# A change to a kernel

A Trainium2 kernel in Tile. Each change is traced through the code before it is run; then its result is given, and at the end why.

## The inputs

From the reference program:

~~~python
D_MODEL = 1024
BATCH = 1
SEQ = 1024
DEPTH = 2
N_MIXERS = 2
PLE_DIM = 256
CONV_DIM = D_MODEL
CONV_WIDTH = 31
HEAD_DIM = 64
HEADS_PER_GROUP = 8
DILATION_GROUPS = ((128, 1), (512, 4), (2048, 16))
N_GROUPS = len(DILATION_GROUPS)
QKV_DIM = N_GROUPS * HEADS_PER_GROUP * HEAD_DIM
ATTN_OUT_DIM = HEADS_PER_GROUP * HEAD_DIM
BLOCK = 128
ROPE_THETA = 500000.0
ROT_DIM = HEAD_DIM // 4
EPS = 1e-6
NEG_INF = -1e30
N_CONV_LAYERS = (DEPTH + 1) // 2
N_ATTN_LAYERS = DEPTH // 2
OUT_SCALE = (2.0 * DEPTH) ** -0.5
PLE_SCALE = 0.5
DEPTH_2 = 1
GRID_W = 64
NA_HEADS = 8
NA_HEAD_DIM = 64
NA_WIDTH = NA_HEADS * NA_HEAD_DIM
NA_ROWS = 8
NA_COLS = 16
RET_HEADS = 4
RET_QK_DIM = 64
RET_V_DIM = 2 * RET_QK_DIM
RET_QK_WIDTH = RET_HEADS * RET_QK_DIM
RET_V_WIDTH = RET_HEADS * RET_V_DIM
RET_CHUNK = 128
ROPE_BASE = 10000.0
MIX_WIDTH = NA_WIDTH + RET_V_WIDTH
IN_WIDTH = 3 * NA_WIDTH + 2 * RET_QK_WIDTH + 2 * RET_V_WIDTH
D_FF = 4 * D_MODEL
NEG = -1e30
F32 = jnp.float32
def setup_inputs(seed=0):
    out = dict(first_inputs(seed))
    for name, value in second_inputs(seed + 1).items():
        if name != "x":
            out[name + "_2"] = value
    return out
def setup_inputs(seed=0):
    import zlib
    import numpy as np
    out = dict(_drawn_inputs(seed))
    spreads = {}
    factors = {'norm_g': 8.0,
     'conv_dw_b': 6.37,
     'conv_ln_g': 8.0,
     'conv_ln_b': 8.0,
     'attn_q_norm': 8.0,
     'attn_k_norm': 8.0,
     'ple_norm_g': 64.0,
     'na_rpb_2': 200.0,
     'ret_norm_gain_2': 51.17,
     'norm_mix_2': 10.303,
     'norm_mlp_2': 51.744,
     'norm_final_2': 19.182}
    for name, (base, spread) in spreads.items():
        noise = np.random.default_rng([zlib.crc32(name.encode()), seed]).standard_normal(out[name].shape)
        drawn = base * np.exp(spread * noise) if base else spread * noise
        out[name] = __import__('jax').numpy.asarray(drawn.astype(out[name].dtype))
    for name, factor in factors.items():
        out[name] = (out[name] * factor).astype(out[name].dtype)
    return out
~~~

## The kernel

This version passes the check below. Parts that the changes do not touch are left out, as marked.

~~~python
import math
from contextlib import ExitStack
import numpy as np
import concourse.bass as bass
import concourse.tile as tile
from concourse import mybir
from concourse.masks import make_identity
F32 = mybir.dt.float32
FR = mybir.dt.float32r
BF = mybir.dt.bfloat16
I32 = mybir.dt.int32
AF = mybir.ActivationFunctionType
ALU = mybir.AluOpType
AX = mybir.AxisListType
PSUM = bass.MemoryType.PSUM
P = 128
S = 1024
D = 1024
KT = D // P
NT = S // P
EPS = 1e-6
NEG = -1e30
TAPS = 31
PAD = TAPS - 1
POOL_TAPS = (12, 12, 12, 12, 12, 12, 12, 11)
W_SIZE = 1024
W_PAIRS = 5
V_LG, V_LB, V_DB, N_VEC = range(4)
G_N0, G_P0, G_N1, G_P1, G_MIX, G_MLP, G_FIN = range(7)
class Kern:
    def __init__(self, tc, A):
        self.tc, self.nc, self.A = tc, tc.nc, A
        self.uid = 0
        self.dma_rr = 0
    def nm(self, s):
        self.uid += 1
        return f"{s}_{self.uid}"
    def pool(self, ctx, name, side=None, space=None, bufs=1):
        kw = dict(name=name, bufs=bufs, reuse_waits="tile")
        if side is not None:
            kw["side"] = side
        if space is not None:
            kw["space"] = space
        return ctx.enter_context(self.tc.tile_pool(**kw))
    def t(self, pool, shape, dt, tag, bufs=1):
        return pool.tile(shape, dt, tag=tag, name=self.nm(tag), bufs=bufs)
    def split(self, hi, lo, src, hi_eng="act", lo_eng="dve"):
        nc = self.nc
        if hi_eng == "act":
            nc.scalar.activation(hi, src, AF.Copy)
        elif hi_eng == "dve":
            nc.vector.tensor_copy(hi, src)
        else:
            nc.gpsimd.tensor_copy(hi, src)
        eng = nc.vector if lo_eng == "dve" else nc.gpsimd
        eng.tensor_tensor(out=lo, in0=src, in1=hi.bitcast(F32), op=ALU.subtract)
    def mm(self, *shape):
        return self.t(self.psm, list(shape) or [P, 512], F32, "mm", 2)
    def tr(self, *shape):
        return self.t(self.psm, list(shape) or [P, 4, P], F32, "tr", 2)
    def split_ps(self, hi, lo, src, scale=1.0):
        self.nc.scalar.activation(hi, src, AF.Copy, scale=scale)
        if scale == 1.0:
            self.nc.vector.tensor_tensor(out=lo, in0=src, in1=hi.bitcast(F32), op=ALU.subtract)
        else:
            self.nc.vector.scalar_tensor_tensor(out=lo, in0=src, scalar=scale, in1=hi.bitcast(F32),
                                                op0=ALU.mult, op1=ALU.subtract)
    def wpieces(self, src, kt, n, hi_eng="act", lo_eng="dve"):
        nc = self.nc
        per = W_SIZE // n
        got = []
        for k0 in range(0, kt, per):
            kk = min(per, kt - k0)
            st = self.t(self.wpool, [P, W_SIZE], F32, "ws", 2)
            nc.sync.dma_start(st[:, : kk * n], src[:, k0 * n : (k0 + kk) * n])
            pool, bufs = self.wpool, W_PAIRS
            if self.w_turn >= W_PAIRS:
                pool, bufs = self.wmore, self.n_more
            self.w_turn = (self.w_turn + 1) % (W_PAIRS + self.n_more)
            hi = self.t(pool, [P, W_SIZE], FR, "wh", bufs)
            lo = self.t(pool, [P, W_SIZE], FR, "wl", bufs)
            self.split(hi[:, : kk * n], lo[:, : kk * n], st[:, : kk * n], hi_eng, lo_eng)
            for k in range(kk):
                got.append((hi[:, k * n : (k + 1) * n], lo[:, k * n : (k + 1) * n]))
        return got
    def mm3(self, out, stat, mov, first, last):
        nc = self.nc
        (sh, sl), (mh, ml) = stat, mov
        nc.tensor.matmul(out, sh, mh, start=first, stop=False)
        nc.tensor.matmul(out, sh, ml, start=False, stop=False)
        nc.tensor.matmul(out, sl, mh, start=False, stop=last)
    def more_weights(self, ctx, n):
        self.n_more, self.w_turn = n, 0
        self.wmore = self.pool(ctx, self.nm("wmore"), side="left") if n else None
    def rstd(self, pool, ssq, n, width, tag="rstd"):
        nc = self.nc
        r = self.t(pool, [P, n], F32, tag, 4)
        nc.gpsimd.tensor_scalar(out=r, in0=ssq, scalar1=1.0 / width, scalar2=EPS, op0=ALU.mult, op1=ALU.add)
        nc.gpsimd.tensor_tensor(out=r, in0=r, in1=self.mhalf[:, :n], op=ALU.pow)
        return r
    def gain(self, pool, n, bufs=2):
        g = self.t(pool, [P, D], F32, "gain", bufs)
        self.nc.scalar.dma_start(g, self.A["gains"][n : n + 1, :].to_broadcast([P, D]))
        return g
    def normed(self, pool, x, gain, junk=None, bufs=2):
        nc = self.nc
        junk = self.t(*(junk or (pool, [P, D], BF, "junk", 1)))
        ssq = self.t(pool, [P, 1], F32, "ssq", 4)
        nc.scalar.activation(junk, x, AF.Square, accum_out=ssq)
        r = self.rstd(pool, ssq, 1, D, "rx")
        h = self.t(pool, [P, D], F32, "h", bufs)
        nc.vector.scalar_tensor_tensor(out=h, in0=x, scalar=r, in1=gain, op0=ALU.mult, op1=ALU.mult)
        return h
    def turn(self, h, hi, lo):
        nc = self.nc
        kt = h.shape[1] // P
        for k0 in range(0, kt, 4):
            kk = min(4, kt - k0)
            pt = self.tr()
            for k in range(kk):
                nc.tensor.transpose(pt[:, k, :], h[:, (k0 + k) * P : (k0 + k + 1) * P], self.ident)
            self.split_ps(hi(k0, kk), lo(k0, kk), pt[:, :kk, :])
    def full_dst(self, T, i):
        def g(k, kk):
            return T[:, k, i * P : (i + 1) * P] if kk == 1 else T[:, k : k + kk, i * P : (i + 1) * P]
        return g
    def tile_dst(self, T):
        def g(k, kk):
            return T[:, k, :] if kk == 1 else T[:, k : k + kk, :]
        return g
    def newH(self):
        return (self.t(self.hpool, [P, KT, S], FR, "Hh"), self.t(self.hpool, [P, KT, S], FR, "Hl"))
    def norm_into(self, pool, x, H, i, gain, junk=None):
        h = self.normed(pool, x, gain, junk)
        self.turn(h, self.full_dst(H[0], i), self.full_dst(H[1], i))
    def setup(self, ctx):
        nc, A = self.nc, self.A
        c = self.pool(ctx, "const", side="left")
        self.cpool = c
        self.ident = self.t(c, [P, P], F32, "ident")
        make_identity(nc, self.ident)
        self.vec = self.t(c, [P, N_VEC * 8], F32, "vec")
        nc.sync.dma_start(self.vec, A["vec"])
        self.wpool = self.pool(ctx, "w", side="left")
        self.hpool = self.pool(ctx, "H", side="right")
        self.psm = self.pool(ctx, "psm", space=PSUM)
        self.mhalf = self.t(c, [P, 16], F32, "mhalf")
        nc.gpsimd.memset(self.mhalf, -0.5)
def ple_proj(K, l, pp, pl):
    nc, A = K.nc, K.A
    w = [K.wpieces(A["ple_w_proj"][l, n], 2, 512) for n in range(2)]
    for i in range(NT):
        pi = K.t(pl, [P, 256], F32, "p", 2)
        nc.sync.dma_start(pi, A["p"][l, i * P : (i + 1) * P, :])
        ph = K.t(pl, [P, 2, P], FR, "ph", 2)
        pq = K.t(pl, [P, 2, P], FR, "pq", 2)
        K.turn(pi, K.tile_dst(ph), K.tile_dst(pq))
        for n in range(2):
            out = K.mm()
            for k in range(2):
                K.mm3(out, (ph[:, k, :], pq[:, k, :]), w[n][k], k == 0, k == 1)
            o = K.t(pl, [P, 512], F32, "sig", 3)
            nc.scalar.activation(o, out, AF.Copy)
            nc.sync.dma_start(pp[l][i * P : (i + 1) * P, n * 512 : (n + 1) * 512], o)
def layer0_segment(K, x_in, x1, x2, pp, zt, sg):
    with ExitStack() as ctx:
        K.more_weights(ctx, 3)
        pl = K.pool(ctx, "l0", side="right")
        ps = K.pool(ctx, "ps0", space=PSUM)
        conv_part(K, x_in, zt, sg, pp, pl, ps)
        return conv_out_part(K, x_in, zt, sg, pp, x1, x2, pl, ps)
def conv_part(K, x_in, zt, sg, pp, pl, ps):
    nc, A = K.nc, K.A
    H = K.newH()
    gn = K.gain(pl, G_N0)
    for i in range(NT):
        xi = K.t(pl, [P, D], F32, "x", 3)
# ... lines 178 to 181 left out
    def chan_gemm(w, n):
        out = K.mm()
        for k in range(KT):
            c = slice(n * 512, (n + 1) * 512)
            K.mm3(out, w[k], (H[0][:, k, c], H[1][:, k, c]), k == 0, k == KT - 1)
        return out
# ... lines 188 to 224 left out
    def gate(m):
        w = K.wpieces(A["conv_w_in"][16 + m], KT, P)
        for n in range(2):
            pg = chan_gemm(w, n)
            g = K.t(pl, [P, 512], F32, "sig", 3)
            nc.scalar.activation(g, pg, AF.Silu)
            nc.sync.dma_start(sg[m][:, n * 512 : (n + 1) * 512], g)
    todo = [(ab, m) for m in range(8)] + [(gate, m) for m in range(8)] + [(lambda l: ple_proj(K, l, pp, pl), 0)]
    lead = {0: 3, 1: 4, 2: 5, 3: 7, 4: 9, 5: 11, 6: 13, 7: 16}
    n = 0
    for m in range(8):
        while n < lead[m]:
            todo[n][0](todo[n][1])
            n += 1
        conv(m)
    for f, a in todo[n:]:
        f(a)
class TokPhase:
    def __init__(self, K, w_src, kt, prep, done, pl, tags=("ah", "al")):
        self.K, self.w_src, self.kt, self.prep_f, self.done = K, w_src, kt, prep, done
        self.pl, self.tags = pl, tags
        self.act, self.w = {}, None
    def load(self):
        if self.w is None:
            self.w = [self.K.wpieces(self.w_src[n], self.kt, 512) for n in range(2)]
    def prep(self, i):
        K = self.K
        hi, lo = [K.t(self.pl, [P, self.kt, P], FR, t, 2 if self.tags[0] != self.tags[1] else 4) for t in self.tags]
        self.act[i] = (hi, lo, self.prep_f(i, hi, lo))
    def gemm(self, i, n):
        K = self.K
        self.load()
        hi, lo, more = self.act[i]
        out = K.mm()
        for k in range(self.kt):
            K.mm3(out, (hi[:, k, :], lo[:, k, :]), self.w[n][k], k == 0, k == self.kt - 1)
        if n == 1:
            self.act.pop(i)
        self.done(i, n, out, more)
def run_tok(phases, fill=None):
    seq = [(p, i) for p in phases for i in range(NT)]
    ready = 0
    def prep(upto):
        nonlocal ready
        while ready < min(len(seq), upto):
            q, j = seq[ready]
            q.prep(j)
            ready += 1
    prep(2)
    if fill is not None:
        fill()
    for m, (p, i) in enumerate(seq):
        if i == 0:
            p.load()
        if i == NT - 2 and p is not phases[-1]:
            prep(m + 2)
            p.gemm(i, 0)
            p.gemm(i + 1, 0)
            p.gemm(i, 1)
            prep(m + 3)
            p.gemm(i + 1, 1)
            prep(m + 4)
        elif i != NT - 1 or p is phases[-1]:
            prep(m + 3)
            p.gemm(i, 0)
            p.gemm(i, 1)
def ple_phase(K, l, x1, x2, pp, gcol, pl, sh=None, **kw):
    nc, A = K.nc, K.A
    gp, gn = K.gain(pl, G_P0 if l == 0 else G_P1), K.gain(pl, gcol)
    junk = (sh, [P, D], BF, "h", 2) if sh else None
    def prep(i, hi, lo):
        xi = K.t(pl, [P, D], F32, "x", 3)
        nc.sync.dma_start(xi, x1[i * P : (i + 1) * P, :])
        h = K.normed(pl, xi, gp, junk)
        K.turn(h, K.tile_dst(hi), K.tile_dst(lo))
        return xi
    def done(i, n, out, more):
        xi, c = more, slice(n * 512, (n + 1) * 512)
        if n == 0:
            ppi[i] = K.t(sh, [P, D], F32, "x", 2) if sh else K.t(pl, [P, D], F32, "pp", 2)
            nc.sync.dma_start(ppi[i], pp[l][i * P : (i + 1) * P, :])
        s = K.t(sh or pl, [P, 512], F32, "sig", 3)
        nc.scalar.activation(s, out, AF.Sigmoid)
        nc.gpsimd.tensor_tensor(out=s, in0=s, in1=ppi[i][:, c], op=ALU.mult)
        nc.vector.tensor_tensor(out=xi[:, c], in0=xi[:, c], in1=s, op=ALU.add)
        if n == 0:
            return
        nc.sync.dma_start(x2[i * P : (i + 1) * P, :], xi)
        if i == 0:
            ph.H = K.newH()
        K.norm_into(pl, xi, ph.H, i, gn, junk)
    ppi = {}
    ph = TokPhase(K, A["ple_w_gate"][l], KT, prep, done, pl, **kw)
    return ph
class Residual:
    def __init__(self, K, x_old, x_new, pl, bufs=3):
        self.K, self.x_old, self.x_new, self.pl, self.bufs = K, x_old, x_new, pl, bufs
        self.x = {}
    def __call__(self, i, n, out):
        K, nc, t, c = self.K, self.K.nc, slice(i * P, (i + 1) * P), slice(n * 512, (n + 1) * 512)
        if n == 0:
            self.x[i] = K.t(self.pl, [P, D], F32, "x", self.bufs)
            nc.sync.dma_start(self.x[i], self.x_old[t, :])
        xi = self.x[i]
        nc.vector.tensor_tensor(out=xi[:, c], in0=out, in1=xi[:, c], op=ALU.add)
        if n == 0:
            return None
        nc.sync.dma_start(self.x_new[t, :], xi)
        return self.x.pop(i)
def conv_out_part(K, x_in, zt, sg, pp, x1, x2, pl, ps):
    nc, A = K.nc, K.A
    def prep(i, hi, lo):
        z = K.t(pl, [P, KT, P], F32, "h", 2)
        g = K.t(pl, [P, KT, P], F32, "pp", 2)
        c = slice(i * P, (i + 1) * P)
        nc.sync.dma_start(z, zt.rearrange("m p t -> p m t")[:, :, c])
        nc.sync.dma_start(g, sg.rearrange("m p t -> p m t")[:, :, c])
        pt = K.t(ps, [P, KT, P], F32, "acc", 2)
        for m in range(KT):
            nc.tensor.transpose(pt[:, m, :], z[:, m, :], K.ident)
        st = K.t(pl, [P, 2, 6], F32, "st", 2)
        for n in range(2):
            nc.vector.bn_stats(st[:, n, :], pt[:, 4 * n : 4 * n + 4, :].rearrange("p a b -> p (a b)"))
        mv = K.t(pl, [P, 2], F32, "mv", 2)
        nc.vector.bn_aggr(mv, st.rearrange("p a b -> p (a b)"))
        r = K.rstd(pl, mv[:, 1:2], 1, 1.0, "rln")
        zn = K.t(pl, [P, KT, P], F32, "h", 2)
        nc.vector.tensor_scalar(out=zn, in0=pt, scalar1=mv[:, 0:1], scalar2=r,
                                op0=ALU.subtract, op1=ALU.mult)
        t = K.t(pl, [P, KT, P], F32, "x", 3)
        for k0 in range(0, KT, 4):
            pb = K.tr()
            for k in range(4):
                nc.tensor.transpose(pb[:, k, :], zn[:, k0 + k, :], K.ident)
            for k in range(4):
                m = k0 + k
                nc.scalar.activation(t[:, m, :], pb[:, k, :], AF.Silu,
                                     scale=K.vec[:, V_LG * 8 + m : V_LG * 8 + m + 1],
                                     bias=K.vec[:, V_LB * 8 + m : V_LB * 8 + m + 1])
        nc.vector.tensor_tensor(out=t, in0=t, in1=g, op=ALU.mult)
        K.split(hi, lo, t)
    add = Residual(K, x_in, x1, pl)
    def done(i, n, out, more):
        add(i, n, out)
    def fill():
        ple_proj(K, 1, pp, pl)
    a = TokPhase(K, A["conv_w_out"], KT, prep, done, pl, tags=("y", "y"))
    b = ple_phase(K, 0, x1, x2, pp, G_N1, pl, tags=("y", "y"))
    run_tok([a, b], fill=fill)
    return b.H
DIL = (1, 4, 16)
ROT = 16
INV_FREQ = [float(v) for v in (np.float32(1.0) / np.power(np.float32(500000.0), np.arange(0, 16, 2, dtype=np.float32) / np.float32(16)))]
TWO_PI = 2.0 * math.pi
RND = 12582912.0
def two_pi_parts():
    a = np.float32(6.28125)
    b = np.float32(np.frombuffer((np.array([TWO_PI - float(a)], np.float32).view(np.uint32) & np.uint32(0xFFFFF000)).tobytes(), np.float32)[0])
    c = np.float32(TWO_PI - float(a) - float(b))
    return float(a), float(b), float(c)
def rope_tables(K, pl, sh):
    nc, A = K.nc, K.A
# ... lines 387 to 390 left out
    nc.vector.tensor_copy(pf, pi)
    ang = K.t(sh, [P, 8, 24], F32, "sig", 3)
    for f in range(8):
        nc.vector.tensor_scalar(out=ang[:, f, :], in0=pf, scalar1=INV_FREQ[f], scalar2=None, op0=ALU.mult)
# ... lines 395 to 412 left out
    gn = K.t(pl, [P, 2, 64], F32, "qkg")
    nc.sync.dma_start(gn, A["qk_gain"])
    TC = K.t(pl, [P, 24, 2, 16], F32, "TC")
    TS = K.t(pl, [P, 24, 2, 16], F32, "TS")
# ... lines 417 to 426 left out
def attn_segment(K, H, y_dram, sh):
    nc, tc, A = K.nc, K.tc, K.A
# ... lines 429 to 431 left out
    with ExitStack() as ctx:
        K.more_weights(ctx, 3)
        pl = K.pool(ctx, "attn", side="right")
        ps = K.pool(ctx, "ps2", space=PSUM)
# ... lines 436 to 440 left out
        gn, TC, TS = rope_tables(K, pl, sh)
        KRh = K.t(pl, [P, 2, 4, P], FR, "KRh")
        KRl = K.t(pl, [P, 2, 4, P], FR, "KRl")
        def tokens(g, s):
            if g == 2:
                return slice(s, S, 8)
            if g == 1:
                return slice(s // 2 + 512 * (s % 2), 512 * (s % 2 + 1), 4)
            return slice(s * P, (s + 1) * P)
        def stat(g, s):
            return lambda k: (H[0][:, k, tokens(g, s)], H[1][:, k, tokens(g, s)])
        def stage_a(c, g, hh, s, w):
# ... lines 453 to 468 left out
            V = K.t(pl, [P, 4, P], FR, "V", 4)
# ... lines 470 to 489 left out
        def stage_b(c, g, hh, s, cur, prev):
# ... lines 491 to 504 left out
            if g == last[hh]:
                G = K.t(sh, [P, D], F32, "x", 2)[:, : 3 * 264].rearrange("p (n d) -> p n d", n=3)
# ... lines 507 to 564 left out
        steps = [(g, hh, s) for g, hh in passes for s in range(NT)]
        ws = {}
        def weights(g, hh):
            if (g, hh) not in ws:
                ws.clear()
                a = A["attn_w_qkv"][g * 2 + hh]
                ws[(g, hh)] = K.wpieces(a[:, : KT * 512], KT, 512), K.wpieces(a[:, KT * 512 :], KT, 256)
            return ws[(g, hh)]
        def run_a(n):
            g, hh, s = steps[n]
            r = stage_a(c, g, hh, s, weights(g, hh))
            c["n"] += 1
            return r
        done = {0: run_a(0)}
        for n, (g, hh, s) in enumerate(steps):
            if n + 1 < len(steps):
                done[n + 1] = run_a(n + 1)
            has_prev = (g == 0 and s > 0) or (g == 1 and s % 2 == 1)
            stage_b(c, g, hh, s, done[n], done[n - 1] if has_prev else None)
            done.pop(n - 1, None)
def attn_out_segment(K, H, y_dram, pp, x2, x3, x4, sh):
    nc, A = K.nc, K.A
    with ExitStack() as ctx:
        K.more_weights(ctx, 3)
        pl = K.pool(ctx, "tok1", side="right")
        wg = K.wpieces(A["attn_w_gate"], KT, 512)
        def prep(i, hi, lo):
            y = K.t(sh, [P, 512], F32, "h", 2)
            t = slice(i * P, (i + 1) * P)
            nc.sync.dma_start(y, y_dram[t, :])
            out = K.mm()
            for k in range(KT):
                K.mm3(out, (H[0][:, k, t], H[1][:, k, t]), wg[k], k == 0, k == KT - 1)
            g = K.t(sh, [P, 512], F32, "sig", 3)
            nc.scalar.activation(g, out, AF.Silu)
            nc.vector.tensor_tensor(out=y, in0=y, in1=g, op=ALU.mult)
            K.turn(y, K.tile_dst(hi), K.tile_dst(lo))
        add = Residual(K, x2, x3, sh, 2)
        def done(i, n, out, more):
            add(i, n, out)
        a = TokPhase(K, A["attn_w_out"], 4, prep, done, sh)
        b = ple_phase(K, 1, x3, x4, pp, G_MIX, pl, sh)
        run_tok([a, b])
        return b.H
NA_BAND = (0, 8, 24, 32)
def decay_tables(K, pl):
    nc, A = K.nc, K.A
    z = K.t(pl, [P, 8], F32, "z")
    nc.sync.dma_start(z, A["decay"])
    cv = K.t(pl, [P, 4], F32, "cvec")
    nc.sync.dma_start(cv, A["ret_idx"])
    diff = K.t(pl, [P, 2, P], F32, "raw", 2)
    nc.sync.dma_start(diff, A["ret_diff"])
    e = K.t(pl, [P, 8], F32, "dec_e")
    nc.scalar.activation(e, z, AF.Exp)
    ts = lambda out, a, s1, s2, o0, o1: nc.vector.tensor_scalar(out=out, in0=a, scalar1=s1, scalar2=s2, op0=o0, op1=o1)
    tt = lambda out, a, b, op: nc.vector.tensor_tensor(out=out, in0=a, in1=b, op=op)
    new = lambda n: K.t(pl, [P, 8], F32, n)
    es, s, s2, a, b, m = new("es"), new("ss"), new("s2"), new("sa"), new("sb8"), new("sm")
    nc.vector.tensor_scalar(out=es, in0=e, scalar1=0.5, scalar2=None, op0=ALU.min)
    ts(a, es, -1.0, 2.0, ALU.mult, ALU.add)
    nc.vector.reciprocal(a, a)
    tt(s, es, a, ALU.mult)
    tt(s2, s, s, ALU.mult)
    nc.vector.memset(a, 1.0 / 19.0)
    for n in range(17, 0, -2):
        tt(a, a, s2, ALU.mult)
        nc.vector.tensor_scalar(out=a, in0=a, scalar1=1.0 / n, scalar2=None, op0=ALU.add)
    tt(a, a, s, ALU.mult)
    nc.vector.tensor_scalar(out=a, in0=a, scalar1=-2.0, scalar2=None, op0=ALU.mult)
    ts(b, e, -1.0, 1.0, ALU.mult, ALU.add)
    nc.vector.tensor_scalar(out=b, in0=b, scalar1=1e-30, scalar2=None, op0=ALU.max)
    nc.scalar.activation(b, b, AF.Ln)
    nc.vector.tensor_scalar(out=m, in0=e, scalar1=0.5, scalar2=None, op0=ALU.is_gt)
    lg = new("lg")
    tt(b, b, a, ALU.subtract)
    tt(b, b, m, ALU.mult)
    tt(lg, a, b, ALU.add)
    DT = K.t(pl, [P, 4, P], F32, "DT")
    for h in range(4):
        nc.vector.tensor_scalar(out=DT[:, h, :], in0=diff[:, 1, :], scalar1=lg[:, 4 + h : 5 + h], scalar2=None, op0=ALU.mult)
        nc.vector.scalar_tensor_tensor(out=DT[:, h, :], in0=diff[:, 0, :], scalar=lg[:, h : h + 1], in1=DT[:, h, :],
                                       op0=ALU.mult, op1=ALU.add)
    nc.scalar.activation(DT, DT, AF.Exp)
    nc.vector.tensor_scalar(out=DT, in0=DT, scalar1=0.125, scalar2=None, op0=ALU.mult)
    xi = K.t(pl, [P, 4, 2], F32, "xi")
    ze = K.t(pl, [P, 4, 2], F32, "ze")
    cd = K.t(pl, [P, 4], F32, "cd")
    for d in range(2):
        l = lg[:, 4 * d : 4 * d + 4]
        nc.vector.tensor_scalar(out=xi[:, :, d], in0=l, scalar1=cv[:, d : d + 1], scalar2=None, op0=ALU.mult)
        nc.vector.tensor_scalar(out=ze[:, :, d], in0=l, scalar1=cv[:, 2 + d : 3 + d], scalar2=None, op0=ALU.mult)
        nc.vector.tensor_scalar(out=cd[64 * d : 64 * d + 64, :], in0=lg[64 * d : 64 * d + 64, 4 * d : 4 * d + 4],
                                scalar1=128.0, scalar2=None, op0=ALU.mult)
    nc.scalar.activation(xi, xi, AF.Exp)
    nc.scalar.activation(ze, ze, AF.Exp)
    nc.vector.tensor_scalar(out=ze, in0=ze, scalar1=0.125, scalar2=None, op0=ALU.mult)
    nc.scalar.activation(cd, cd, AF.Exp)
    return DT, xi, ze, cd
def mix_segment(K, H, mix, sgd):
    nc, tc, A = K.nc, K.tc, K.A
    nvd = tc.dram_tile([S, 8, P], FR, name="nvd")
    nqd = tc.dram_tile([4, 2, 2, P, S], FR, name="nqd")
    with ExitStack() as ctx:
        K.more_weights(ctx, 0)
        ev = K.pool(ctx, "ev", side="left")
        ps = K.pool(ctx, "ps4", space=PSUM)
        w = {}
        def tok_gemm(name, i):
            if name not in w:
                w[name] = K.wpieces(A[name], KT, 512)
            out = K.mm()
            t = slice(i * P, (i + 1) * P)
            for k in range(KT):
                K.mm3(out, (H[0][:, k, t], H[1][:, k, t]), w[name][k], k == 0, k == KT - 1)
            return out
        def nv(i):
            out = tok_gemm("w_in2_nv", i).rearrange("p (h d) -> p h d", h=8)
            v = K.t(ev, [P, 8, 2, 64], FR, "ev", 2)
            K.split_ps(v[:, :, 0, :], v[:, :, 1, :], out)
            nc.gpsimd.dma_start(nvd[i * P : (i + 1) * P], v.rearrange("p h x d -> p h (x d)"))
        def nqk(pr, which, n):
            name = f"nqk{pr}{which}"
            if name not in w:
# ... lines 689 to 700 left out
        def rgate(half, i):
            name = f"rg{half}"
            if name not in w:
                w[name] = K.wpieces(A["w_in2_rg"][half], KT, 256)
            out = K.mm(P, 256)
            t, c = slice(i * P, (i + 1) * P), slice(half * 256, (half + 1) * 256)
            for k in range(KT):
                K.mm3(out, (H[0][:, k, t], H[1][:, k, t]), w[name][k], k == 0, k == KT - 1)
            g = K.t(ev, [P, 256], F32, "ev", 2)
            nc.scalar.activation(g, out, AF.Copy)
            nc.sync.dma_start(sgd[t, c], g)
        nqks = [[(nqk, (pr, wh, n)) for wh in range(2) for n in range(2)] for pr in range(4)]
        rgs = [(rgate, (half, i)) for half in range(2) for i in range(NT)]
        todo = [(nv, (i,)) for i in range(NT)] + nqks[0]
        def fill(n):
            for _ in range(min(n, len(todo))):
                f, a = todo.pop(0)
                f(*a)
        with ExitStack() as c2:
            retention(K, mix, tok_gemm, fill, K.pool(c2, "ret", side="right"), ps)
        fill(len(todo))
        steps = [(1, 2, 3, 4, 6, 7), (1, 2, 3, 4, 5, 6, 7), (1, 2, 3, 4, 5, 6, 7), (0, 1, 2, 3, 4, 5, 6, 7)]
        plan = []
        for pr in range(4):
            mine = (nqks[pr + 1] if pr < 3 else []) + [rgs.pop(0) for _ in range(len(steps[pr]) - (4 if pr < 3 else 0))]
            plan.append(dict(zip(steps[pr], mine)))
        with ExitStack() as c2:
            neighbourhood(K, mix, nvd, nqd, plan, K.pool(c2, "na", side="right"), ps)
def retention(K, mix, tok_gemm, fill, pl, ps):
    nc, tc, A = K.nc, K.tc, K.A
    DT, xi, ze, cd = decay_tables(K, pl)
    cs = K.t(pl, [P, 2, NT, 32], F32, "cs")
    nc.sync.dma_start(cs, A["ret_trig"])
    vd = tc.dram_tile([NT, P, 4, 2, P], FR, name="rvd")
    qk = [None] * NT
    kv = [None] * NT
    for i in range(NT):
        out = tok_gemm("w_in2_rqk", i)
        raw = K.t(pl, [P, 8, 64], F32, "raw", 2)
        nc.scalar.activation(raw, out.rearrange("p (h d) -> p h d", h=8), AF.Copy)
        r = K.t(pl, [P, 8, 64], F32, "rqk", NT)
        c = cs[:, 0, i, :].unsqueeze(1).to_broadcast([P, 8, 32])
        s = cs[:, 1, i, :].unsqueeze(1).to_broadcast([P, 8, 32])
        tt = K.t(pl, [P, 2, 8, 32], F32, "kz", 2)
        t1, t2 = tt[:, 0], tt[:, 1]
        g = nc.gpsimd
        g.tensor_tensor(out=t1, in0=raw[:, :, 32:64], in1=s, op=ALU.mult)
        g.tensor_tensor(out=r[:, :, 0:32], in0=raw[:, :, 0:32], in1=c, op=ALU.mult)
# ... lines 749 to 782 left out
    def zeros():
        z = K.t(pl, [P, 4, P], F32, "raw", 2)
        nc.gpsimd.memset(z, 0.0)
        return z
    fill(2)
    for i in range(NT):
# ... lines 789 to 808 left out
        sh = K.t(pl, [P, 4, P], FR, "rsh", 2)
# ... lines 810 to 816 left out
        for hp in range(2):
            o = K.t(ps, [P, 2, 2, P], F32, "o", 2)
            for a in range(2):
                h = 2 * hp + a
                nc.tensor.matmul(o[:, a], sh[:, h, :], v[:, h, :, :], start=True, stop=False)
                nc.tensor.matmul(o[:, a, 0, :], sl[:, h, :], v[:, h, 0, :], start=False, stop=False)
                nc.tensor.matmul(o[:, a], th[:, 4 + h, :], stt[:, h, :, :], start=False, stop=False)
                nc.tensor.matmul(o[:, a, 0, :], tl[:, 4 + h, :], stt[:, h, 0, :], start=False, stop=True)
            hs = slice(2 * hp, 2 * hp + 2)
            nc.scalar.activation(r[:, hs, :], o[:, :, 1, :], AF.Copy)
            nc.vector.tensor_tensor(out=r[:, hs, :], in0=o[:, :, 0, :], in1=r[:, hs, :], op=ALU.add)
# ... lines 828 to 832 left out
        rs = K.rstd(pl, mv[:, :, 1], 4, 1.0, "rrs")
        for h in range(4):
            nc.vector.tensor_scalar(out=r[:, h, :], in0=r[:, h, :], scalar1=mv[:, h, 0:1], scalar2=rs[:, h : h + 1],
                                    op0=ALU.subtract, op1=ALU.mult)
        nc.sync.dma_start(mix[i * P : (i + 1) * P, 512:1024], r)
        fill(2 if i < 5 else 0)
def neighbourhood(K, mix, nvd, nqd, plan, pl, ps):
    nc, tc, A = K.nc, K.tc, K.A
    mixv = mix.rearrange("(r c) f -> r c f", c=64)
    vv = nvd.rearrange("(b r c) h e -> r c b (h e)", b=4, r=4)
    def load(pr):
        qk = []
        for which in range(2):
            t = [K.t(pl, [P, S], FR, "nqk", 8) for _ in range(2)]
            for x in range(2):
                nc.gpsimd.dma_start(t[x], nqd[pr, which, x])
            qk.append(t)
        VB = K.t(pl, [P, 4, 4, 2 * P], FR, "VB", 2)
        for cb in range(4):
            for row in range(4):
                lo = NA_BAND[cb]
                nc.gpsimd.dma_start(VB[32 * row : 32 * row + 32, cb],
                                    vv[row, lo : lo + 32, :, 2 * pr * P : 2 * (pr + 1) * P])
        return qk, VB
    def attend(pr, got):
        ((qh, ql), (kh, kl)), VB = got
        nxt = None
        for ab in range(2):
            bias = []
            for a in range(2):
                b = K.t(pl, [P, 3, 384], F32, "bias", 2)
                nc.sync.dma_start(b, A["na_bias"][2 * pr + a, :, ab])
                bias.append(b)
            for cb in range(4):
                lo = NA_BAND[cb]
                step = 4 * ab + cb
                if step in plan[pr]:
                    f, args = plan[pr][step]
                    f(*args)
                if step == 5 and pr < 3:
                    nxt = load(pr + 1)
                o = K.t(ps, [P, 2, P], F32, "o", 2)
                og = K.t(pl, [P, 2, 64], F32, "no", 2)
                for a in range(2):
                    r = slice(64 * a, 64 * a + 64)
                    qv = lambda T: T[r, (4 * ab + cb) * P : (4 * ab + cb + 1) * P]
                    kv = lambda T: T[r].rearrange("p (r c) -> p r c", c=64)[:, 4 * ab : 4 * ab + 12, lo : lo + 32]
                    sp = K.t(ps, [P, 384], F32, "s", 2)
                    K.mm3(sp, (qv(qh), qv(ql)), (kv(kh), kv(kl)), True, True)
                    pe = K.t(pl, [P, 384], F32, "npe", 3)
                    ms = K.t(pl, [P, 3], F32, "nms", 4)
                    nc.vector.tensor_tensor_reduce(out=pe, in0=sp, in1=bias[a][:, (0, 1, 1, 2)[cb], :], scale=-1.0, scalar=3e38,
                                                   op0=ALU.add, op1=ALU.min, accum_out=ms[:, 0:1])
                    nc.scalar.activation(pe, pe, AF.Exp, scale=-1.0, bias=ms[:, 0:1], accum_out=ms[:, 1:2])
                    pt = K.tr(P, 3, P)
                    for b in range(3):
                        nc.tensor.transpose(pt[:, b, :], pe[:, b * P : (b + 1) * P], K.ident)
                    Th = K.t(pl, [P, 3, P], FR, "nTh", 2)
                    Tl = K.t(pl, [P, 3, P], FR, "nTl", 2)
                    K.split_ps(Th, Tl, pt)
                    for b in range(3):
                        vb = VB[:, cb, ab + b, a * P : (a + 1) * P]
                        nc.tensor.matmul(o[:, a, :], Th[:, b, :], vb, start=b == 0, stop=False)
                        nc.tensor.matmul(o[:, a, 0:64], Tl[:, b, :], vb[:, 0:64], start=False, stop=b == 2)
                    rd = ms[:, 2:3]
                    nc.vector.reciprocal(rd, ms[:, 1:2])
                    nc.scalar.activation(og[:, a, :], o[:, a, 64:128], AF.Copy, scale=rd)
                    nc.vector.scalar_tensor_tensor(out=og[:, a, :], in0=o[:, a, 0:64], scalar=rd, in1=og[:, a, :],
                                                   op0=ALU.mult, op1=ALU.add)
                nc.sync.dma_start(mixv[8 * ab : 8 * ab + 8, 16 * cb : 16 * cb + 16, pr * P : (pr + 1) * P], og)
        return nxt
    got = load(0)
    for pr in range(4):
        got = attend(pr, got)
def mix_out_segment(K, mix, sgd, x4, x5):
    nc, A = K.nc, K.A
    with ExitStack() as ctx:
        K.more_weights(ctx, 3)
        pl = K.pool(ctx, "tok2", side="right")
        gm = K.gain(pl, G_MLP, 1)
        rgain = K.t(pl, [P, 512], F32, "rgain")
        nc.sync.dma_start(rgain, A["ret_gain"])
        H = K.newH()
        def prep(i, hi, lo):
            y = K.t(pl, [P, D], F32, "y", 2)
            nc.sync.dma_start(y, mix[i * P : (i + 1) * P, :])
            g = K.t(pl, [P, 512], F32, "gs", 2)
            nc.sync.dma_start(g, sgd[i * P : (i + 1) * P, :])
            nc.gpsimd.tensor_tensor(out=y[:, 512:1024], in0=y[:, 512:1024], in1=rgain, op=ALU.mult)
            nc.scalar.activation(g, g, AF.Silu)
            nc.vector.tensor_tensor(out=y[:, 512:1024], in0=y[:, 512:1024], in1=g, op=ALU.mult)
            K.turn(y, K.tile_dst(hi), K.tile_dst(lo))
        add = Residual(K, x4, x5, pl)
        def done(i, n, out, more):
            xi = add(i, n, out)
            if xi is not None:
                K.norm_into(pl, xi, H, i, gm)
        run_tok([TokPhase(K, A["w_out2"], KT, prep, done, pl)])
    return H
def mlp_segment(K, x5, H, out):
    nc, tc, A = K.nc, K.tc, K.A
    with ExitStack() as ctx:
        K.more_weights(ctx, 1)
        pl = K.pool(ctx, "mlp", side="right")
        ps = K.pool(ctx, "ps6", space=PSUM)
        xs = []
        for i in range(NT):
            xi = K.t(pl, [P, D], F32, "xres", NT)
            nc.sync.dma_start(xi, x5[i * P : (i + 1) * P, :])
            xs.append(xi)
        gf = K.gain(pl, G_FIN, 1)
        NF = 4096 // P
        def up(fs):
            ws = [K.wpieces(A["w_up"][f], KT, P) for f in fs]
            us = [[K.t(pl, [P, S], FR, u, 4) for u in ("uh", "ul")] for f in fs]
            for n in range(2):
                c = slice(n * 512, (n + 1) * 512)
                for w, (uh, ul) in zip(ws, us):
                    o = K.mm()
                    for k in range(KT):
                        K.mm3(o, w[k], (H[0][:, k, c], H[1][:, k, c]), k == 0, k == KT - 1)
                    r = K.t(pl, [P, 512], F32, "relu", 2)
                    nc.scalar.activation(r, o, AF.Relu)
                    nc.vector.tensor_tensor(out=r, in0=o, in1=r, op=ALU.mult)
                    K.split(uh[:, c], ul[:, c], r)
            return us
        def down(us, f0):
            ws = [K.wpieces(A["w_down"][f0 + j], 1, D)[0] for j in range(len(us))]
            for i in range(NT):
                for n in range(2):
                    c = slice(n * 512, (n + 1) * 512)
                    o = K.t(ps, [P, 512], F32, "acc", 4)
                    for j, (uh, ul) in enumerate(us):
                        t = slice(i * P, (i + 1) * P)
                        K.mm3(o, (uh[:, t], ul[:, t]), (ws[j][0][:, c], ws[j][1][:, c]), j == 0, j == len(us) - 1)
                    nc.vector.tensor_tensor(out=xs[i][:, c], in0=o, in1=xs[i][:, c], op=ALU.add)
        us = up(range(4))
        for f in range(0, NF, 2):
            down(us[:2], f)
            us = us[2:] + (up((f + 4, f + 5)) if f + 4 < NF else [])
        for i in range(NT):
            junk = K.t(pl, [P, D], BF, "junk", 1)
            ssq = K.t(pl, [P, 1], F32, "ssq", 4)
            nc.scalar.activation(junk, xs[i], AF.Square, accum_out=ssq)
            r = K.rstd(pl, ssq, 1, D, "rx")
            nc.vector.scalar_tensor_tensor(out=xs[i], in0=xs[i], scalar=r, in1=gf, op0=ALU.mult, op1=ALU.mult)
            nc.sync.dma_start(out[i * P : (i + 1) * P, :], xs[i])
def dump(K, src, out):
    with ExitStack() as c2:
        pl = K.pool(c2, "dump", side="right")
        for i in range(NT):
            o = K.t(pl, [P, D], F32, "o", 2)
            K.nc.sync.dma_start(o[:, :src.shape[1]], src[i * P : (i + 1) * P, :])
            K.nc.sync.dma_start(out[i * P : (i + 1) * P, :src.shape[1]], o[:, :src.shape[1]])
def first_norm(K, x, gcol):
    H = K.newH()
    with ExitStack() as c:
        pl = K.pool(c, "norm", side="right")
        gcol = K.gain(pl, gcol)
        for i in range(NT):
            xi = K.t(pl, [P, D], F32, "x", 2)
            K.nc.scalar.dma_start(xi, x[i * P : (i + 1) * P, :])
            K.norm_into(pl, xi, H, i, gcol)
    return H
def program(tc, A, out, upto=99, start=0):
    K = Kern(tc, A)
    def dram(name, shape):
        return tc.dram_tile(shape, F32, name=name)
    with ExitStack() as ctx:
        K.setup(ctx)
        x0 = A["x"]
        pp = [dram(f"pp{l}", [S, D]) for l in range(2)]
        x1, x2, x3, x4 = [dram(f"x{j}", [S, D]) for j in range(1, 5)]
        y = dram("y", [S, 512])
        if start == 0:
            zt, sg = dram("zt", [KT, P, S]), dram("sg", [KT, P, S])
            H1 = layer0_segment(K, x0, x1, x2, pp, zt, sg)
            if upto == 0:
                return dump(K, x2, out)
        if start == 1:
            H1 = first_norm(K, x0, G_N1)
        if start <= 1:
            with ExitStack() as c2:
                sh = K.pool(c2, "both", side="right")
                attn_segment(K, H1, y, sh)
                if upto == 1:
                    return dump(K, y, out)
                H2 = attn_out_segment(K, H1, y, pp, x2, x3, x4, sh)
        if start == 2:
            H2 = first_norm(K, x0, G_MIX)
            x4 = x0
        mix, sgd = dram("mix", [S, D]), dram("sgd", [S, 512])
        if start <= 2:
            mix_segment(K, H2, mix, sgd)
            if upto == 2:
                return dump(K, mix, out)
            x5 = dram("x5", [S, D])
            H3 = mix_out_segment(K, mix, sgd, x4, x5)
        else:
            H3 = first_norm(K, x0, G_MLP)
            x5 = x0
        mlp_segment(K, x5, H3, out)
def chunked(w, n):
    k, m = w.shape
    return np.ascontiguousarray(
        w.reshape(k // P, P, m // n, n).transpose(2, 1, 0, 3).reshape(m // n, P, (k // P) * n))
def cols(v):
    return np.asarray(v).reshape(8, P).T
# ... lines 1041 to 1101 left out
    tiles = []
# ... lines 1103 to 1114 left out
def kernel(**inputs):
# ... lines 1116 to 1119 left out
    A = {n[3:]: nc.dram_tensor(n, a.shape, mybir.dt.from_np(a.dtype), kind="ExternalInput").ap()
         for n, a in arrays.items()}
    out = nc.dram_tensor("out", (S, D), F32, kind="ExternalOutput").ap()
# ... lines 1123 to 1127 left out
~~~

## The check

Each version is built for the chip and then run in the instruction-level simulator with its race detector on. The run must end, and the outputs must be finite and agree with the reference within bounds. A version can fail by a data race, a semaphore race, a deadlock, NaN or inf, wrong values, a read of memory that it has not written, or a refusal by the build. The simulator fills memory that was never written with NaN and refuses most reads of bytes that still belong to an earlier tile. Tile gives a tile its slot at its first write; tiles of one tag take their slots in the order in which the code first writes them, while other ready work may be reordered; a deadlock over slots is found when the kernel is built.

## Change 1, to the kernel above

~~~diff
--- before.py
+++ after.py
@@ -89,8 +89,8 @@
         nc.tensor.matmul(out, sh, mh, start=first, stop=False)
         nc.tensor.matmul(out, sh, ml, start=False, stop=False)
         nc.tensor.matmul(out, sl, mh, start=False, stop=last)
-    def more_weights(self, ctx, n):
-        self.n_more, self.w_turn = n, 0
+    def more_weights(self, ctx, n, turn=0):
+        self.n_more, self.w_turn = n, turn
         self.wmore = self.pool(ctx, self.nm("wmore"), side="left") if n else None
     def rstd(self, pool, ssq, n, width, tag="rstd"):
         nc = self.nc
@@ -102,13 +102,13 @@
         g = self.t(pool, [P, D], F32, "gain", bufs)
         self.nc.scalar.dma_start(g, self.A["gains"][n : n + 1, :].to_broadcast([P, D]))
         return g
-    def normed(self, pool, x, gain, junk=None, bufs=2):
+    def normed(self, pool, x, gain, junk=None, h=None):
         nc = self.nc
-        junk = self.t(*(junk or (pool, [P, D], BF, "junk", 1)))
+        junk = self.t(pool, [P, D], BF, "junk", 1) if junk is None else junk
         ssq = self.t(pool, [P, 1], F32, "ssq", 4)
         nc.scalar.activation(junk, x, AF.Square, accum_out=ssq)
         r = self.rstd(pool, ssq, 1, D, "rx")
-        h = self.t(pool, [P, D], F32, "h", bufs)
+        h = self.t(pool, [P, D], F32, "h", 2) if h is None else h
         nc.vector.scalar_tensor_tensor(out=h, in0=x, scalar=r, in1=gain, op0=ALU.mult, op1=ALU.mult)
         return h
     def turn(self, h, hi, lo):
@@ -130,8 +130,8 @@
         return g
     def newH(self):
         return (self.t(self.hpool, [P, KT, S], FR, "Hh"), self.t(self.hpool, [P, KT, S], FR, "Hl"))
-    def norm_into(self, pool, x, H, i, gain, junk=None):
-        h = self.normed(pool, x, gain, junk)
+    def norm_into(self, pool, x, H, i, gain, junk=None, h=None):
+        h = self.normed(pool, x, gain, junk, h)
         self.turn(h, self.full_dst(H[0], i), self.full_dst(H[1], i))
     def setup(self, ctx):
         nc, A = self.nc, self.A
@@ -240,20 +240,20 @@
     for f, a in todo[n:]:
         f(a)
 class TokPhase:
-    def __init__(self, K, w_src, kt, prep, done, pl, tags=("ah", "al")):
+    def __init__(self, K, w_src, kt, prep, done, pl, tags=("ah", "al"), bufs=2):
         self.K, self.w_src, self.kt, self.prep_f, self.done = K, w_src, kt, prep, done
-        self.pl, self.tags = pl, tags
-        self.act, self.w = {}, None
-    def load(self):
-        if self.w is None:
-            self.w = [self.K.wpieces(self.w_src[n], self.kt, 512) for n in range(2)]
+        self.pl, self.tags, self.bufs = pl, tags, bufs
+        self.act, self.w = {}, {}
+    def load(self, n):
+        if n not in self.w:
+            self.w[n] = self.K.wpieces(self.w_src[n], self.kt, 512)
     def prep(self, i):
         K = self.K
-        hi, lo = [K.t(self.pl, [P, self.kt, P], FR, t, 2 if self.tags[0] != self.tags[1] else 4) for t in self.tags]
+        hi, lo = [K.t(self.pl, [P, self.kt, P], FR, t, self.bufs) for t in self.tags]
         self.act[i] = (hi, lo, self.prep_f(i, hi, lo))
     def gemm(self, i, n):
         K = self.K
-        self.load()
+        self.load(n)
         hi, lo, more = self.act[i]
         out = K.mm()
         for k in range(self.kt):
@@ -275,7 +275,8 @@
         fill()
     for m, (p, i) in enumerate(seq):
         if i == 0:
-            p.load()
+            p.load(0)
+            p.load(1)
         if i == NT - 2 and p is not phases[-1]:
             prep(m + 2)
             p.gemm(i, 0)
@@ -291,11 +292,11 @@
 def ple_phase(K, l, x1, x2, pp, gcol, pl, sh=None, **kw):
     nc, A = K.nc, K.A
     gp, gn = K.gain(pl, G_P0 if l == 0 else G_P1), K.gain(pl, gcol)
-    junk = (sh, [P, D], BF, "h", 2) if sh else None
+    junk = lambda: K.t(sh, [P, D], BF, "h", 2) if sh else None
     def prep(i, hi, lo):
         xi = K.t(pl, [P, D], F32, "x", 3)
         nc.sync.dma_start(xi, x1[i * P : (i + 1) * P, :])
-        h = K.normed(pl, xi, gp, junk)
+        h = K.normed(pl, xi, gp, junk())
         K.turn(h, K.tile_dst(hi), K.tile_dst(lo))
         return xi
     def done(i, n, out, more):
@@ -312,18 +313,18 @@
         nc.sync.dma_start(x2[i * P : (i + 1) * P, :], xi)
         if i == 0:
             ph.H = K.newH()
-        K.norm_into(pl, xi, ph.H, i, gn, junk)
+        K.norm_into(pl, xi, ph.H, i, gn, junk())
     ppi = {}
     ph = TokPhase(K, A["ple_w_gate"][l], KT, prep, done, pl, **kw)
     return ph
 class Residual:
-    def __init__(self, K, x_old, x_new, pl, bufs=3):
-        self.K, self.x_old, self.x_new, self.pl, self.bufs = K, x_old, x_new, pl, bufs
+    def __init__(self, K, x_old, x_new, new):
+        self.K, self.x_old, self.x_new, self.new = K, x_old, x_new, new
         self.x = {}
     def __call__(self, i, n, out):
         K, nc, t, c = self.K, self.K.nc, slice(i * P, (i + 1) * P), slice(n * 512, (n + 1) * 512)
         if n == 0:
-            self.x[i] = K.t(self.pl, [P, D], F32, "x", self.bufs)
+            self.x[i] = self.new(i)
             nc.sync.dma_start(self.x[i], self.x_old[t, :])
         xi = self.x[i]
         nc.vector.tensor_tensor(out=xi[:, c], in0=out, in1=xi[:, c], op=ALU.add)
@@ -363,13 +364,13 @@
                                      bias=K.vec[:, V_LB * 8 + m : V_LB * 8 + m + 1])
         nc.vector.tensor_tensor(out=t, in0=t, in1=g, op=ALU.mult)
         K.split(hi, lo, t)
-    add = Residual(K, x_in, x1, pl)
+    add = Residual(K, x_in, x1, lambda i: K.t(pl, [P, D], F32, "x", 3))
     def done(i, n, out, more):
         add(i, n, out)
     def fill():
         ple_proj(K, 1, pp, pl)
-    a = TokPhase(K, A["conv_w_out"], KT, prep, done, pl, tags=("y", "y"))
-    b = ple_phase(K, 0, x1, x2, pp, G_N1, pl, tags=("y", "y"))
+    a = TokPhase(K, A["conv_w_out"], KT, prep, done, pl, tags=("y", "y"), bufs=4)
+    b = ple_phase(K, 0, x1, x2, pp, G_N1, pl, tags=("y", "y"), bufs=4)
     run_tok([a, b], fill=fill)
     return b.H
 DIL = (1, 4, 16)
@@ -599,7 +600,7 @@
             nc.scalar.activation(g, out, AF.Silu)
             nc.vector.tensor_tensor(out=y, in0=y, in1=g, op=ALU.mult)
             K.turn(y, K.tile_dst(hi), K.tile_dst(lo))
-        add = Residual(K, x2, x3, sh, 2)
+        add = Residual(K, x2, x3, lambda i: K.t(sh, [P, D], F32, "x", 2))
         def done(i, n, out, more):
             add(i, n, out)
         a = TokPhase(K, A["attn_w_out"], 4, prep, done, sh)
@@ -661,7 +662,7 @@
     nc.vector.tensor_scalar(out=ze, in0=ze, scalar1=0.125, scalar2=None, op0=ALU.mult)
     nc.scalar.activation(cd, cd, AF.Exp)
     return DT, xi, ze, cd
-def mix_segment(K, H, mix, sgd):
+def mix_segment(K, H, mix, sgd, sh_ctx, mix_out):
     nc, tc, A = K.nc, K.tc, K.A
     nvd = tc.dram_tile([S, 8, P], FR, name="nvd")
     nqd = tc.dram_tile([4, 2, 2, P, S], FR, name="nqd")
@@ -719,13 +720,14 @@
         with ExitStack() as c2:
             retention(K, mix, tok_gemm, fill, K.pool(c2, "ret", side="right"), ps)
         fill(len(todo))
-        steps = [(1, 2, 3, 4, 6, 7), (1, 2, 3, 4, 5, 6, 7), (1, 2, 3, 4, 5, 6, 7), (0, 1, 2, 3, 4, 5, 6, 7)]
+        sh = K.pool(sh_ctx, "both2", side="right")
         plan = []
-        for pr in range(4):
-            mine = (nqks[pr + 1] if pr < 3 else []) + [rgs.pop(0) for _ in range(len(steps[pr]) - (4 if pr < 3 else 0))]
-            plan.append(dict(zip(steps[pr], mine)))
+        for pr in range(3):
+            plan.append({n: [f] for n, f in enumerate(nqks[pr + 1] + [rgs.pop(0) for _ in range(4)])})
+        plan.append({0: [rgs.pop(0)], 1: [rgs.pop(0)], 2: [rgs.pop(0)], 3: [rgs.pop(0)],
+                     4: [(mix_out.begin, (sh,))], 5: [(mix_out.early, (0,))], 6: [(mix_out.early, (1,))], 7: [(mix_out.early, (2,))]})
         with ExitStack() as c2:
-            neighbourhood(K, mix, nvd, nqd, plan, K.pool(c2, "na", side="right"), ps)
+            neighbourhood(K, mix, nvd, nqd, plan, K.pool(c2, "na", side="right"), sh, ps)
 def retention(K, mix, tok_gemm, fill, pl, ps):
     nc, tc, A = K.nc, K.tc, K.A
     DT, xi, ze, cd = decay_tables(K, pl)
@@ -836,18 +838,18 @@
                                     op0=ALU.subtract, op1=ALU.mult)
         nc.sync.dma_start(mix[i * P : (i + 1) * P, 512:1024], r)
         fill(2 if i < 5 else 0)
-def neighbourhood(K, mix, nvd, nqd, plan, pl, ps):
+def neighbourhood(K, mix, nvd, nqd, plan, pl, sh, ps):
     nc, tc, A = K.nc, K.tc, K.A
     mixv = mix.rearrange("(r c) f -> r c f", c=64)
     vv = nvd.rearrange("(b r c) h e -> r c b (h e)", b=4, r=4)
     def load(pr):
         qk = []
         for which in range(2):
-            t = [K.t(pl, [P, S], FR, "nqk", 8) for _ in range(2)]
+            t = [K.t(sh, [P, S], FR, "q4", 8) for _ in range(2)]
             for x in range(2):
                 nc.gpsimd.dma_start(t[x], nqd[pr, which, x])
             qk.append(t)
-        VB = K.t(pl, [P, 4, 4, 2 * P], FR, "VB", 2)
+        VB = K.t(sh, [P, 4, 4, 2 * P], FR, "VB", 2)
         for cb in range(4):
             for row in range(4):
                 lo = NA_BAND[cb]
@@ -866,8 +868,7 @@
             for cb in range(4):
                 lo = NA_BAND[cb]
                 step = 4 * ab + cb
-                if step in plan[pr]:
-                    f, args = plan[pr][step]
+                for f, args in plan[pr].get(step, ()):
                     f(*args)
                 if step == 5 and pr < 3:
                     nxt = load(pr + 1)
@@ -904,31 +905,57 @@
     got = load(0)
     for pr in range(4):
         got = attend(pr, got)
-def mix_out_segment(K, mix, sgd, x4, x5):
-    nc, A = K.nc, K.A
-    with ExitStack() as ctx:
-        K.more_weights(ctx, 3)
-        pl = K.pool(ctx, "tok2", side="right")
-        gm = K.gain(pl, G_MLP, 1)
-        rgain = K.t(pl, [P, 512], F32, "rgain")
-        nc.sync.dma_start(rgain, A["ret_gain"])
-        H = K.newH()
-        def prep(i, hi, lo):
-            y = K.t(pl, [P, D], F32, "y", 2)
-            nc.sync.dma_start(y, mix[i * P : (i + 1) * P, :])
-            g = K.t(pl, [P, 512], F32, "gs", 2)
-            nc.sync.dma_start(g, sgd[i * P : (i + 1) * P, :])
-            nc.gpsimd.tensor_tensor(out=y[:, 512:1024], in0=y[:, 512:1024], in1=rgain, op=ALU.mult)
-            nc.scalar.activation(g, g, AF.Silu)
-            nc.vector.tensor_tensor(out=y[:, 512:1024], in0=y[:, 512:1024], in1=g, op=ALU.mult)
-            K.turn(y, K.tile_dst(hi), K.tile_dst(lo))
-        add = Residual(K, x4, x5, pl)
-        def done(i, n, out, more):
-            xi = add(i, n, out)
-            if xi is not None:
-                K.norm_into(pl, xi, H, i, gm)
-        run_tok([TokPhase(K, A["w_out2"], KT, prep, done, pl)])
-    return H
+class MixOut:
+    def __init__(self, K, mix, sgd, x4, x5):
+        self.K, self.mix, self.sgd, self.x4, self.x5 = K, mix, sgd, x4, x5
+    def begin(self, sh):
+        K, nc = self.K, self.K.nc
+        R = [K.t(sh, [P, 4, D], F32, "VB", 2) for _ in range(2)]
+        self.x = [R[0][:, 0, :], R[1][:, 0, :], R[1][:, 1, :]]
+        self.y = [R[0][:, 1, :], R[0][:, 2, :]]
+        self.g = [R[0][:, 3, 0:512], R[1][:, 2, 0:512]]
+        self.junk = R[1][:, 2, 512:1024].bitcast(BF)
+        self.gm = R[1][:, 3, :]
+        self.rgain = R[0][:, 3, 512:1024]
+        self.sh = sh
+        nc.sync.dma_start(self.rgain, K.A["ret_gain"])
+        self.ph = TokPhase(K, K.A["w_out2"], KT, self.prep, self.done, sh, tags=("q4", "q4"), bufs=8)
+        self.add = Residual(K, self.x4, self.x5, lambda i: self.x[i % 3])
+    def prep(self, i, hi, lo):
+        K, nc = self.K, self.K.nc
+        y, g, t = self.y[i % 2], self.g[i % 2], slice(i * P, (i + 1) * P)
+        nc.sync.dma_start(y, self.mix[t, :])
+        nc.sync.dma_start(g, self.sgd[t, :])
+        nc.gpsimd.tensor_tensor(out=y[:, 512:1024], in0=y[:, 512:1024], in1=self.rgain, op=ALU.mult)
+        nc.scalar.activation(g, g, AF.Silu)
+        nc.vector.tensor_tensor(out=y[:, 512:1024], in0=y[:, 512:1024], in1=g, op=ALU.mult)
+        K.turn(y, K.tile_dst(hi), K.tile_dst(lo))
+    def done(self, i, n, out, more):
+        xi = self.add(i, n, out)
+        if xi is not None:
+            self.K.norm_into(self.pl, xi, self.H, i, self.gm, self.junk, self.K.t(self.sh, [P, D], F32, "q4", 8))
+    def early(self, step):
+        ph = self.ph
+        if step == 0:
+            ph.prep(0)
+        else:
+            ph.prep(1) if step == 1 else None
+            ph.gemm(step - 1, 0)
+    def rest(self):
+        K, nc = self.K, self.K.nc
+        with ExitStack() as ctx:
+            K.more_weights(ctx, 3, 4)
+            self.pl = K.pool(ctx, "tok2", side="right")
+            nc.scalar.dma_start(self.gm, K.A["gains"][G_MLP : G_MLP + 1, :].to_broadcast([P, D]))
+            self.H = K.newH()
+            ph = self.ph
+            for i in range(NT):
+                if i + 2 < NT and i + 2 >= 2:
+                    ph.prep(i + 2)
+                if i >= 2:
+                    ph.gemm(i, 0)
+                ph.gemm(i, 1)
+        return self.H
 def mlp_segment(K, x5, H, out):
     nc, tc, A = K.nc, K.tc, K.A
     with ExitStack() as ctx:
@@ -1023,11 +1050,13 @@
             x4 = x0
         mix, sgd = dram("mix", [S, D]), dram("sgd", [S, 512])
         if start <= 2:
-            mix_segment(K, H2, mix, sgd)
-            if upto == 2:
-                return dump(K, mix, out)
             x5 = dram("x5", [S, D])
-            H3 = mix_out_segment(K, mix, sgd, x4, x5)
+            with ExitStack() as c2:
+                mix_out = MixOut(K, mix, sgd, x4, x5)
+                mix_segment(K, H2, mix, sgd, c2, mix_out)
+                if upto == 2:
+                    return dump(K, mix, out)
+                H3 = mix_out.rest()
         else:
             H3 = first_norm(K, x0, G_MLP)
             x5 = x0
~~~

### Trace

1. The diff, hunk by hunk.
 - `more_weights` gains `turn`, the starting value of the weight ring.
 - `normed` and `norm_into` take ready tiles for `junk` and `h` instead of tuple and bufs.
 - `TokPhase` takes `bufs`, and keeps `w` as a dict loaded per half; `run_tok` calls `load(0)`, `load(1)`.
 - `ple_phase` makes `junk` a lambda; `Residual` takes a maker `new(i)`; both callers and the `bufs=4` on tag `y` follow.
 - `mix_segment` takes `sh_ctx` and `mix_out`, opens pool `both2` on the right, and builds a new `plan` of lists.
 - `neighbourhood` moves the q/k tiles to tag `q4` (8) and `VB` (2) into `both2`, and runs each list of the plan.
 - `MixOut` replaces `mix_out_segment`: two `VB`-tagged tiles `R` carved by hand, activations on `q4`, `early` work inside pair 3, the remainder in `rest`.
 - `program` opens `c2` and calls `mix_out.rest()`.

2. Layer 0 and the attention output. Do the helper rewrites change tile order or counts? Tag `y` had 4 buffers because both names matched; now `bufs=4` is passed to both phases. The attention phases keep `ah`/`al` at 2. `junk()` is evaluated just before `normed`, and nothing allocates between that and the former place. With `sh` None, the lambda returns None and `normed` makes its own tile. `load(0)` then `load(1)` issue the same eight pieces as the list did. These hunks are neutral.

3. The plan. `nqks[pr + 1]` has 4 entries and 4 `rgs` follow, so steps 0 to 7 of pairs 0, 1 and 2 are filled. That uses 12 of the 16 `rgs`; pair 3 takes the other 4 at steps 0 to 3. The `nqk` of the next pair ends at step 3, and `load(pr + 1)` runs at step 5, so `nqd` is written before it is read. `sgd` is complete after step 3 of pair 3, before `early(0)` reads it at step 5.
 `mix` rows 0 to 127 lie in `ab == 0`, whose last store for pair 3 is in step 3; tile 1 (rows 128 to 255) is also in `ab == 0`. So both mix reads follow their writers in the code.

4. `q4` slots. Each `load` takes 4. Loads 0 to 3 take 16 tiles over 8 slots, so load 3 occupies the slots of load 1, and the slots of load 2 come free when pair 2 ends. `prep(0)` and `prep(1)` take 2 each, exactly those 4. No shortage arises here.

5. `VB` slots. Call them a and b. Load 0 gets a, load 1 gets b, load 2 gets a, load 3 gets b. `begin` makes `R[0]` and `R[1]` at pair 3, step 4, but a slot is given at the first write. `R[0]` is first written by `nc.sync.dma_start(self.rgain, ...)`; pair 2 is over, so a is available. `R[1]` then needs b, because a is held by `R[0]`. Slot b holds the V tile of pair 3, read by `vb = VB[:, cb, ab + b, a * P : (a + 1) * P]` up to step 7, the very last one.

6. When is `R[1]` first written? `early(0)` at step 5 runs `prep(0)`: `y[0] = R[0][:, 1, :]`, `g[0] = R[0][:, 3, 0:512]`, all in `R[0]`. `early(1)` at step 6 runs `ph.prep(1)`: `y[1] = R[0][:, 2, :]`, but `g[1] = R[1][:, 2, 0:512]`. So `nc.sync.dma_start(g, self.sgd[t, :])` in `prep(1)` is the first write of `R[1]`, and it stands in the code before the attention of step 6 and of step 7.
 That DMA cannot have a slot until the matmuls of steps 6 and 7 that read `VB` are done.

7. Could the scheduler simply put those attention steps ahead of the waiting DMA? Other ready work may be reordered, so the position in the sync queue alone does not close this. The question is whether anything else ties steps 6 and 7 behind `prep(1)`.
 `prep(1)` continues with `tensor_tensor(out=y[:, 512:1024], in0=y[:, 512:1024], in1=g, ...)`, then `K.turn`. `turn` takes two `tr` tiles. The first (k0 = 0) transposes columns 0 to 511, which do not need `g`. The second (k0 = 4) transposes columns 512 to 1023, which do. So the first write of that second `tr` tile depends on `g`.

8. Attention in step 6 takes `pt = K.tr(P, 3, P)`, tag `tr` of the same pool `psm`, with 2 buffers. Tiles of one tag are first written in the code's order. So the `pt` of step 6 cannot be first written before the second `tr` tile of `prep(1)`. The two buffers do not help, since the rule concerns order and not room.
 Without `pt`, `K.split_ps(Th, Tl, pt)` has no input, `nc.tensor.matmul(o[:, a, :], Th[:, b, :], vb, ...)` does not run, and the V tile of pair 3 is not released.

9. The cycle in full: g DMA of `prep(1)` needs slot b; slot b needs the `VB` matmuls of steps 6 and 7; those need `pt` of step 6; `pt` comes after the second `tr` tile of `prep(1)`; that tile needs `y * g`; and this needs the g DMA. Every edge is a data dependency, a slot release or the order within a tag. No reordering breaks it.
 Is there another slot for `R[1]`? The tag has `bufs` 2 everywhere, and `R[0]` stays alive into `rest`, where `x[0]` and `y` are used. None is free.

10. Remaining places. In `early(2)`, `gemm(1, 0)` reaches `self.x[1] = R[1][:, 0, :]` and would wait on the same slot b at step 7. `done` touches `self.pl` and `self.H` only when `n == 1`, which occurs only in `rest` after both are set. `gm` is loaded in `rest` before its first use.
 The `rest` loop prepares tiles 2 to 7, and runs half 0 for i >= 2 and half 1 for all, so each half runs once per tile. With `w_turn` started at 4, the four pieces of half 1 go to `w` once and `wmore` three times, leaving the four of half 0 alive in the 5 pairs.
 Space in `rest`: H 64 KiB, `both2` 32 + 32, `w` 48, `wmore` 24, together 200 KiB plus about 1 KiB of small tiles, under the roughly 208 KiB the Trainium skill gives for usable SBUF ("SBUF — State Buffer").
 `junk` is 512 fp32 bitcast to 1024 bf16, the right width, and shares no columns with `g[1]`.

11. Weighing. The helper changes, plan, weight ring and space hold up. The fault is `g[1]` placed in `R[1]`, whose slot is still the live V tile of pair 3, while the `tr` order holds that pair's last steps behind it. It holds on every schedule and is met when slots are assigned, before any simulated value. The forecast is a deadlock over slots, reported at build.

Verdict before the run: it deadlocks (chance of passing: 4 in 100).

### Result

The version deadlocked.

~~~text
DeadlockException: Deadlock detected!
Tile VB_3399_17728 (needed by I-18071, InstDMACopy from kernel.py::949) is waiting for a slot of tag 'VB' of pool 'both2' (bufs=2); all of that tag's slots are held by VB_3283_17163, VB_3398_17727.
Tile ws_3494_18113 (needed by I-18114, InstDMACopy from kernel.py::75) is waiting for a slot of tag 'ws' of pool 'w' (bufs=2); all of that tag's slots are held by ws_3488_18101, ws_3491_18107.
Tile npe_3473_18040 (needed by I-18042, InstCustomDveAnt from kernel.py::885) is waiting for a slot of tag 'npe' of pool 'na' (bufs=3); all of that tag's slots are held by npe_3452_17935, npe_3458_17960, npe_3467_18015.
Tile mm_3507_18188 (needed by I-18189, InstMatmult from kernel.py::89) is waiting for a slot of tag 'mm' of pool 'psm' (bufs=2); all of that tag's slots are held by mm_3463_17982, mm_3497_18119.
If the tiles on a line above must be live at the same time, raise bufs= for their tag or give some of them another tag.
  line 1152, in kernel: with tile.TileContext(nc, schedule_with_timeline_sim=True) as tc:
~~~

## Trying a fix

Steps 5 to 9 found it: `VB_3283_17163` is pair 3's V tile, `VB_3398_17727` is `R[0]`, `VB_3399_17728` is `R[1]`. The named writer, line 949, is the later `gm` load. The `npe` tiles await the blocked transposes. Repair: `g[1]` must leave `R[1]`.

~~~diff
--- before.py
+++ after.py
@@ -914,5 +914,5 @@
         self.x = [R[0][:, 0, :], R[1][:, 0, :], R[1][:, 1, :]]
         self.y = [R[0][:, 1, :], R[0][:, 2, :]]
-        self.g = [R[0][:, 3, 0:512], R[1][:, 2, 0:512]]
+        self.g = [R[0][:, 3, 0:512]] * 2
         self.junk = R[1][:, 2, 512:1024].bitcast(BF)
         self.gm = R[1][:, 3, :]
~~~

`prep(1)` now writes only `R[0]` and `q4`, so its second `tr` tile no longer waits for `VB`. `R[1]` is first written by the `x[1]` load of `gemm(1, 0)` at step 7; that holds one `mm` tile, which attention does not need, so pair 3 can finish. The shared `g` adds an ordinary wait between successive preps and no space. The remaining risk is a later fault in `rest`, hidden until now. Chance of passing: 82 in 100.

The patched version passed the check.

The run confirms that the cycle over `VB` is gone; the patched version was not run on a chip. It cures the fault. `prep(1)` does not write "only `R[0]` and `q4`": `K.turn` also writes two `tr` tiles. Nor is it so that "`g[1]` must leave `R[1]`": moving `prep(1)` and `gemm(1, 0)` behind pair 3's attention would also break the cycle. The patch gives up the two-deep `g` ring, so the next tile's `g` load waits for the last product with `g`, in `rest` too.

## Why change 1 failed

The deciding rule is that of the stated check: tiles of one tag are first written in code order. So a `tr` tile whose input waits for a slot holds back each later `tr` tile, also those whose readers would release that slot.

Before the change, `mix_out_segment` ran after all attention and took `y` and `gs` from its own pool `tok2`. No transpose of it stood before an attention transpose, and none of its tiles needed a `VB` slot.

On a chip. The build stops while the instructions are being ordered, so no program exists and nothing reaches a chip.

The trace in hindsight. The forecast was right, by the real cause. Steps 6 to 9 decided it: `g[1] = R[1][:, 2, 0:512]`, then the second `tr` tile, then step 6's `pt`. The VB line settles step 5's slot count, and the held npe tiles fit step 8's claim that step 6's transposes never start.

Step 2 is false in one count: "the same eight pieces" holds for kt 8, but `attn_w_out` has kt 4, so two pieces per half and four in all; the conclusion of equal order stands.

Step 10's recount holds: 64 + 32 + 32 + 48 + 24 = 200 KiB. Its wait of `x[1]` on slot b is no cycle: the patched version keeps it and passed. The message prints the `gm` load rather than the `g` load, so that the `g` load closes the cycle rests on code order; the pass after moving `g[1]` alone bears it out.

To carry over. When work of a later phase is moved ahead of a loop's last steps and its buffers reuse that loop's tag, find the first write of each new tile, and check that no tile order in a shared tag, here `tr`, holds the slot's last readers behind that write.
